# Hybrid block: attention, gated linear recurrence, mixing and gated feed-forward

A Trainium2 kernel in Tile, and a series of changes to it. Each change is traced through the code, then its result is given.

The kernel streams weight matrices from DRAM through the three-slot tag `"raw"`, splits them on ScalarE and VectorE into a rounded high part and a remainder, and multiplies them on TensorE into the PSUM pools `accp` and `auxp`, four banks each. The main loop walks `items`: it prepares an item `AHEAD` steps early, multiplies the current one, and advances generators held in `evacs`, `turns` and `lanes`. The generators `attention` and `recurrence` run in `lanes`, one stage per step, between the matmuls of the projection blocks. `recurrence` fills the matrix `at` from a diagonal and from levels of doubling width, and `Wide` blocks with `by7` steps use sums of operands to save products. Under `tc.manual_schedule()` the written order gives each engine its stream, and Tile adds the semaphores and the waits for slots.

## The inputs

The reference program's inputs, by name, type and shape:

~~~text
x: float32 [1, 256, 2048]
w_in: float32 [1, 2048, 17408]
w_attn_branch: float32 [1, 1024, 2048]
w_hgrn_branch: float32 [1, 1024, 2048]
w_mix_out: float32 [1, 2048, 2048]
hgrn_lower_bounds: float32 [2, 1024]
hgrn_norm_gain: float32 [1, 1024]
norm_mix_pre: float32 [1, 2048]
norm_mix_post: float32 [1, 2048]
w_ffn_gate_up: float32 [1, 2048, 11264]
w_ffn_down: float32 [1, 5632, 2048]
norm_ffn_pre: float32 [1, 2048]
norm_ffn_post: float32 [1, 2048]
~~~

## The kernel

This version passes the check below. Parts that the changes do not touch are left out, as marked.

~~~python
from collections import deque
from contextlib import ExitStack
from itertools import product
import numpy as np
import concourse.bacc as bacc
import concourse.bass as bass
import concourse.tile as tile
from concourse import mybir
from concourse._compat import with_exitstack
from concourse.bass_utils import run_bass_kernel_spmd
from concourse.masks import make_identity
F32 = mybir.dt.float32
F32R = mybir.dt.float32r
I32 = mybir.dt.int32
AF = mybir.ActivationFunctionType
OP = mybir.AluOpType
P = 128
S = 256
D = 2048
KD = D // P
FF = 5632
KF = FF // P
HD = 128
HW = 1024
EPS = 1e-6
QSCALE = HD ** -0.5
LEVELS = (1, 2, 4, 8, 16, 32)
COL_Q, COL_K, COL_V = 0, 3072, 6144
COL_QR, COL_FR, COL_IR, COL_GR = 9216, 10240, 11264, 12288
COL_GA, COL_GB = 13312, 15360
H7 = (0, 1, 2)
PLAIN = [(m, 0) for m in range(KD // 2)]
GATE_UP = [(3, 0), (4, 0), (0, 1), (5, 0), (1, 1), (6, 0), (2, 1), (7, 0)]
MIX = [
    [(2, 0), (3, 0), (4, 0), (0, 1), (5, 0), (6, 0), (1, 1), (7, 0)],
    [(2, 0), (3, 0), (0, 1), (4, 0), (1, 1), (5, 0), (6, 0), (7, 0)],
]
GATE_UP4 = [(4, 0), (5, 0), (0, 2), (1, 1), (6, 0), (2, 2), (3, 1), (7, 0)]
PLACE = (0, 2, 1, 3)
DOWN = [[(m, m in by7) for m in range(KF // 2)] for by7 in (range(4, 20, 3), range(3, 19, 3))]
N_F, N_RAW, N_SPLIT, AHEAD, WARM, BRIDGE = 15, 3, 3, 2, 8, 6
class Block:
    def __init__(self, kind, w, nk, col, xs, evac, pre=None, mid=None, post=None):
        self.kind, self.w, self.nk, self.col = kind, w, nk, col
        self.xs, self.evac = xs, evac
        self.pre, self.mid, self.post = pre, mid, post
        self.per = 4 if kind == "W" else 2
        self.width = 1024 // self.per
        self.steps = nk // self.per
        self.banks = None
class Wide:
    def __init__(self, w, cols, order, xs, seven, evac, flip, prep=None, pre=None, mid=None,
                 turn=None, halves=False):
        self.w, self.cols, self.order, self.xs, self.seven = w, cols, order, xs, seven
        self.evac, self.flip, self.prep, self.pre, self.mid = evac, flip, prep, pre, mid
        self.turn, self.halves, self.post = turn, halves, None
        self.last7 = max((i for i, (m, s) in enumerate(order) if s), default=None)
        self.bank, self.open, self.rest = {}, set(), None
class Joined:
    def __init__(self, first, second):
        self.parts, self.n = (first, second), first.shape[-1]
    def __getitem__(self, at):
        rows, c = at
        if c.stop <= self.n:
            return self.parts[0][rows, c]
        return self.parts[1][rows, c.start - self.n : c.stop - self.n]
@with_exitstack
def tile_hybrid_block(ctx: ExitStack, tc: tile.TileContext, t, out):
    nc = tc.nc
    PSUM = bass.MemoryType.PSUM
    cpool = ctx.enter_context(tc.tile_pool(name="cpool", bufs=1, reuse_waits="tile"))
    stream = ctx.enter_context(tc.tile_pool(name="stream", bufs=1, reuse_waits="tile"))
    rpool = ctx.enter_context(tc.tile_pool(name="rpool", bufs=1, reuse_waits="tile"))
    hpool = ctx.enter_context(tc.tile_pool(name="hpool", bufs=1, reuse_waits="tile"))
    accp = ctx.enter_context(tc.tile_pool(name="accp", bufs=4, space=PSUM))
    auxp = ctx.enter_context(tc.tile_pool(name="auxp", bufs=4, space=PSUM))
    ctx.enter_context(tc.manual_schedule())
    serial = [0]
    def nm(s):
        serial[0] += 1
        return f"{s}_{serial[0]}"
    def rslot(s):
        return rpool.tile([P, 1024], F32R, tag="r", bufs=16, name=nm(s))
    def hslot(s):
        return hpool.tile([P, 2, 512], F32, tag="h", bufs=4, name=nm(s))
    def aux():
        return auxp.tile([P, 512], F32, tag="aux", name=nm("aux"))
    def acc_bank():
        return accp.tile([P, 512], F32, tag="acc", name=nm("acc"))
    def p3(s, dtype, n, bufs, tag=None):
        return wide_pool[-1].tile([P, n], dtype, tag=tag or s, bufs=bufs, name=nm(s))
    def small(s, n=8, bufs=6):
        return cpool.tile([P, n], F32, tag=f"small{n}", bufs=bufs, name=nm(s))
    def mm(ps, lhsT, rhs, start, stop):
        nc.tensor.matmul(ps, lhsT, rhs, start=start, stop=stop, skip_group_check=True)
    def rsqrt_mean(dst, ss, n, bias=None):
        w = ss.shape[-1]
# ... lines 98 to 107 left out
        nc.vector.scalar_tensor_tensor(
            out=dst, in0=a, scalar=1.5, in1=y, op0=OP.add, op1=OP.mult
        )
    warm = cpool.tile([P, 512], mybir.dt.bfloat16, name="warm")
    nc.vector.memset(warm, 0.0)
    ones = cpool.tile([P, P], F32, name="ones")
    nc.gpsimd.memset(ones, 1.0)
    onesr = cpool.tile([P, P], F32R, name="onesr")
    nc.vector.tensor_copy(onesr, ones)
    ident = cpool.tile([P, P], F32, name="ident")
    make_identity(nc, ident)
    eps = cpool.tile([P, 16], F32, name="eps")
    nc.gpsimd.memset(eps[:, 0:1], EPS)
    nc.gpsimd.memset(eps[:, 1:2], -0.5 * EPS)
    rowg = cpool.tile([48, P], F32, name="rowg")
    nc.scalar.dma_start(rowg[0:16], t["norm_mix_pre"][0].rearrange("(a p) -> a p", p=P))
    nc.gpsimd.dma_start(rowg[16:32], t["norm_ffn_pre"][0].rearrange("(a p) -> a p", p=P))
    nc.gpsimd.dma_start(
        rowg[32:48], t["hgrn_lower_bounds"].rearrange("l (a p) -> (l a) p", p=P)
    )
    nc.scalar.preload_act_table_set("natural_log_exp_and_others")
    colg = cpool.tile([P, 48], F32, name="colg")
    r1c = cpool.tile([P, 2], F32, name="r1c")
    rzc = cpool.tile([P, 2], F32, name="rzc")
    r2c = cpool.tile([P, 2], F32, name="r2c")
    r3c = cpool.tile([P, 2], F32, name="r3c")
    rowb = cpool.tile([P, S], F32, name="rowb")
    dram = ctx.enter_context(
        tc.tile_pool(name="dram", bufs=1, space=bass.MemoryType.DRAM, reuse_waits="tile")
    )
    ph1 = ExitStack()
    kp = ph1.enter_context(tc.tile_pool(name="kp", bufs=1, reuse_waits="tile"))
    amask = kp.tile([P, 2, 512], F32, name="amask")
    lmask = kp.tile([P, len(LEVELS), 64], F32, name="lmask")
    tabs = kp.tile([P, 4, S], F32, name="tabs")
    lb = kp.tile([P, 120], F32, name="lb")[:, :8]
    lb1 = kp.tile([P, 8], F32, name="lb1")
    ph0 = ExitStack()
    wide_pool = [ph0.enter_context(tc.tile_pool(name="p0", bufs=1, reuse_waits="tile"))]
    cs = wide_pool[0].tile([P, 2, S], F32, name="cs")
    gainr = wide_pool[0].tile([P, HW], F32, name="gainr")
    fp = []
    def fslot(s):
        return fp[0].tile([P, 1024], F32, tag="f", bufs=N_F, name=nm(s))
    def ptile(s):
        pool, n = (wide_pool[-1], 2) if wide_pool else (fp[0], 5)
        return pool.tile([P, 512], F32, tag="p", bufs=n, name=nm(s))
    def end_phase0():
        flush(evacs)
        ph0.close()
        wide_pool.pop()
        fp.append(ph1.enter_context(tc.tile_pool(name="fp", bufs=1, reuse_waits="tile")))
        attnT.append(Split("attnT", 8))
        recT.append(Split("recT", 8))
# ... lines 162 to 164 left out
    def add(*args, **kw):
        b = Block(*args, **kw)
        blocks.append(b)
        for c in range(b.steps):
# ... lines 169 to 172 left out
            chunks.append([b, c, None, None, None])
    def add_wide(w, nk, col, xs, ev, post=None):
        for i in range(2):
            add("W", w, nk, col + 256 * i, xs, both_halves(ev, i), post=post if i == 0 else None)
    def both_halves(ev, i):
        def go(banks):
            s = ptile("sum").rearrange("p (h t) -> p h t", h=2)
            for n, ps in enumerate(banks):
                nc.scalar.activation(s[:, n, :], ps[:, S:], AF.Copy)
            for n, ps in enumerate(banks):
                nc.vector.tensor_add(s[:, n, :], ps[:, :S], s[:, n, :])
            yield from ev(i, s)
        return go
    def add_wide_block(*args, **kw):
        b = Wide(*args, **kw)
        wides.append(b)
        for i in range(len(b.order)):
            n = len(steps)
            slots.append(lambda n=n: load_wide(n))
            items.append((steps, n, len(slots) - 1))
            steps.append([b, i, None, None])
    def load_upto(n):
        while loaded[0] <= min(n, len(slots) - 1):
            slots[loaded[0]]()
            loaded[0] += 1
    def raw_slot():
        return stream.tile([P, 2048], F32, tag="raw", bufs=N_RAW, name=nm("raw"))
# ... lines 200 to 210 left out
    def load_wide(n, pieces=None):
        b, i = steps[n][:2]
        m, by7 = b.order[i]
        if steps[n][2] is None:
            steps[n][2] = raw_slot()
        if by7 == 2:
            pieces = ((0, (1,)), (1, (0, 1)))
        raw = steps[n][2]
        for g, ks in pieces or ((0, (0, 1)), (1, (0, 1))):
            at = g * 1024 + ks[0] * 512
            src = b.w[
                (2 * m + ks[0]) * P : (2 * m + ks[-1] + 1) * P, b.cols[g] : b.cols[g] + 512
            ]
            nc.sync.dma_start(
                raw[:, at : at + 512 * len(ks)].rearrange("p (k c) -> p k c", k=len(ks)),
                src.rearrange("(k p) c -> p k c", p=P),
            )
    pre, pre_in = {}, {}
    def weight_sums(jobs):
        for n in jobs:
            x = fp[0].tile([P, 2048], F32, tag="pre", bufs=1, name=nm("pre"))
            b, i = steps[n][:2]
            m = b.order[i][0]
            for g in range(2):
                nc.sync.dma_start(
                    x[:, g * 1024 : (g + 1) * 1024].rearrange("p (k c) -> p k c", k=2),
                    b.w[2 * m * P : (2 * m + 2) * P, b.cols[g] : b.cols[g] + 512]
                    .rearrange("(k p) c -> p k c", p=P),
                )
            for _ in range(4):
                yield
            r = [x[:, q * 512 : (q + 1) * 512] for q in range(4)]
            nc.vector.tensor_sub(r[2], r[2], r[0])
            nc.vector.tensor_sub(r[0], r[1], r[0])
            yield
            nc.vector.tensor_add(r[1], r[1], r[2])
            nc.vector.tensor_sub(r[3], r[3], r[1])
            yield
            pre[n] = dram.tile([P, 2048], F32, name=nm("presum"))
            nc.scalar.dma_start(pre[n], x)
            yield
    def fetch_sums(i):
        if i < len(items) and items[i][0] is steps:
            n = items[i][1]
            if n in pre:
                pre_in[n] = [rslot("s").bitcast(F32) for _ in range(2)]
                for h in range(2):
                    nc.sync.dma_start(pre_in[n][h], pre[n][:, h * 1024 : (h + 1) * 1024])
    def ahead_of_time():
        if fp and back:
            advance(back)
    def split(i):
        if i < len(items):
            kind, n = items[i][:2]
            (split_wide if kind is steps else split_chunk)(n)
    def prepare(i):
        split(i + AHEAD)
        fetch_sums(i + AHEAD + 2)
        if i + AHEAD < len(items):
            load_upto(items[i + AHEAD][2] + N_RAW)
    def multiply(i):
        kind, n = items[i][:2]
        if kind is chunks:
            multiply_chunk(n)
            return
        b, c = steps[n][:2]
        def between():
            if b.mid:
                b.mid(c)
                prepare(i)
            advance_lanes()
        multiply_wide(n, between=between)
    def wslot():
        return stream.tile([P, 2048], F32R, tag="w", bufs=N_SPLIT, name=nm("w"))
    def split_chunk(j):
        raw, w = chunks[j][2], wslot()
        chunks[j][3:] = wh, wl = w[:, :1024], w[:, 1024:]
        nc.scalar.activation(wh, raw, AF.Copy)
        nc.vector.tensor_sub(wl, raw, wh.bitcast(F32))
    def split_first(n, at):
        b, i, raw = steps[n][:3]
        if steps[n][3] is None:
# ... lines 293 to 297 left out
    def multiply_chunk(j, sides=(0, 1)):
# ... lines 299 to 302 left out
        for s in sides:
            if s == 1 and c == 0 and b.mid:
                b.mid()
            for kk in range(b.per):
                k = b.per * c + kk
                first, last = k == 0, k == b.nk - 1
                xh, xl, both = b.xs(k)
                if b.kind == "N":
                    ps = b.banks[s]
                    sh, sl = (x[:, s * P : (s + 1) * P] for x in (xh, xl))
                    mm(ps, sh, wh[:, kk, :], first, False)
                    mm(ps, sh, wl[:, kk, :], False, False)
                    mm(ps, sl, wh[:, kk, :], False, last)
                    continue
                h, l = (w[:, kk, s * P : (s + 1) * P] for w in (wh, wl))
                pair = [(b.banks[s], h, both), (b.banks[s][:, :S], l, xh)]
                for i, (ps, x, y) in enumerate(pair if k % 2 == 0 else pair[::-1]):
                    mm(ps, x, y, first and i == 0, last and i == 1)
    def split_wide(n):
        b, i, raw = steps[n][:3]
        m, by7 = b.order[i]
        prep = b.prep(m, by7) if b.prep else iter(())
        next(prep, None)
        if (b, i) == spare:
            hi = p3("spare", F32R, 2048, 1, "sum")
            lo = Joined(p3("spare", F32R, 1536, 4, "d"), p3("spare", F32R, 512, 4, "d"))
            nc.scalar.activation(hi, raw, AF.Copy)
            for c in (slice(0, 1536), slice(1536, 2048)):
                nc.vector.tensor_sub(lo[:, c], raw[:, c], hi[:, c].bitcast(F32))
            steps[n][3] = hi, lo
            return
        hi, lo = wslot(), p3("wl", F32R, 2048, 3)
        if not by7:
            for c in (slice(0, 1024), slice(1024, 2048)) if b.halves else (slice(0, 2048),):
                nc.scalar.activation(hi[:, c], raw[:, c], AF.Copy)
                next(prep, None)
                nc.vector.tensor_sub(lo[:, c], raw[:, c], hi[:, c].bitcast(F32))
            steps[n][3] = hi, lo
            return
        d = raw[:, 512:]
        if by7 == 2:
            for c, x in zip((slice(0, 1024), slice(1024, 2048)), pre_in.pop(n)):
                nc.scalar.activation(hi[:, c], x, AF.Copy)
                nc.vector.tensor_sub(lo[:, c], x, hi[:, c].bitcast(F32))
            dhi, dlo = p3("dh", F32R, 1536, 4, "d"), p3("dl", F32R, 1536, 4, "d")
            nc.scalar.activation(dhi, d, AF.Copy)
            nc.vector.tensor_sub(dlo, d, dhi.bitcast(F32))
            steps[n][3] = hi, lo, dhi, dlo
            return
        s = p3("sum", F32, 2048, 1)
        nc.vector.tensor_sub(
            s[:, :1024].rearrange("p (a c) -> p a c", a=2),
            raw[:, 512:1536].rearrange("p (a c) -> p a c", a=2),
            raw[:, None, :512].to_broadcast([P, 2, 512]),
        )
        nc.scalar.activation(hi[:, :1024], s[:, :1024], AF.Copy)
        nc.vector.tensor_add(s[:, 1024:1536], raw[:, 512:1024], s[:, 512:1024])
        nc.vector.tensor_sub(s[:, 1536:], raw[:, 1536:], s[:, 1024:1536])
        nc.scalar.activation(hi[:, 1024:], s[:, 1024:], AF.Copy)
        next(prep, None)
        dhi, dlo = p3("dh", F32R, 1536, 4, "d"), p3("dl", F32R, 1536, 4, "d")
        nc.scalar.activation(dhi, d, AF.Copy)
        for c in (slice(0, 1024), slice(1024, 2048)):
            nc.vector.tensor_sub(lo[:, c], s[:, c], hi[:, c].bitcast(F32))
        next(prep, None)
        nc.vector.tensor_sub(dlo, d, dhi.bitcast(F32))
        steps[n][3] = hi, lo, dhi, dlo
    def multiply_wide(n, sides=(0, 1), groups=(0, 1), between=lambda: None):
        b, i = steps[n][:2]
        m, by7 = b.order[i]
        def bank(key, side):
            if key not in b.bank:
                b.bank[key] = acc_bank() if b.flip != (side == 1) else aux()
            return b.bank[key]
        def prod(key, x, w, j, last=False):
            ps = bank(key, 0 if type(key) is tuple else 1)
            wh, wl = (v[:, j * 512 : (j + 1) * 512] for v in w)
            mm(ps, x[0], wh, key not in b.open, False)
            mm(ps, x[0], wl, False, False)
            mm(ps, x[1], wh, False, last)
            b.open.add(key)
        def act_of(s, k):
            return [x[:, s * P : (s + 1) * P] for x in b.xs(2 * m + k)[:2]]
# ... lines 386 to 402 left out
        def by_raw():
            prod((0, 1), act_of(0, 1), d, 2)
            prod((0, 0), sums(3), d, 0)
            prod("p1", act_of(0, 0), d, 1, last)
        def by_sums():
            prod("p6", sums(1), t, at[2], last)
            prod("p5", sums(0), t, at[1], last)
            prod("p7", sums(2), t, at[0], last)
            prod((1, 1), act_of(1, 1), t, at[3])
# ... lines 412 to 437 left out
    def sums_of(dst):
        return lambda n: (dst[:, 0, n, :], dst[:, 1, n, :])
# ... lines 440 to 452 left out
    class Split:
        def __init__(self, s, nk, slot=rslot):
            self.flat = [slot(s) for _ in range(nk // 2)]
            self.slots = [x.rearrange("p (k z t) -> p k z t", k=2, z=2) for x in self.flat]
            self.there = set()
        def __call__(self, k):
            x = self.slots[k // 2]
            both = self.flat[k // 2][:, k % 2 * 512 : k % 2 * 512 + 512]
            return x[:, k % 2, 0, :], x[:, k % 2, 1, :], both
        def f32(self, k):
            return self(k)[0].bitcast(F32)
        def put(self, n, src):
            self.high(n, src)
            self.low(n, src)
        def high(self, n, src):
            nc.scalar.activation(self.slots[n][:, :, 0, :], src, AF.Copy)
        def low(self, n, src):
            x = self.slots[n]
            nc.vector.tensor_sub(x[:, :, 1, :], src, x[:, :, 0, :].bitcast(F32))
            self.there.add(n)
        def after(self, q):
            def x(k):
                while k // 2 not in self.there:
                    advance(q)
                return self(k)
            return x
        def turned(self, src, n0, n):
            for i in range(n):
# ... lines 481 to 488 left out
                yield
    def transpose_in(src, gcol, dst, c, apart=False):
        ps = []
        for k in (2 * c, 2 * c + 1):
# ... lines 493 to 495 left out
            for b in range(2):
# ... lines 497 to 500 left out
                )
        def high(kk):
            k = 2 * c + kk
            nc.scalar.activation(dst(k)[0], ps[kk], AF.Copy, scale=gcol[:, k : k + 1])
        def low(kk):
            k = 2 * c + kk
            nc.vector.scalar_tensor_tensor(
                out=dst(k)[1], in0=ps[kk], scalar=gcol[:, k : k + 1],
                in1=dst.f32(k), op0=OP.mult, op1=OP.subtract,
            )
        if apart:
            return high, low
        high(0), high(1), low(0), low(1)
    def row_broadcast(dst, rc):
        ds = [small("diag", P, 2) for _ in range(2)]
        for b in range(2):
            nc.vector.tensor_scalar(ds[b], ident, rc[:, b : b + 1], None, op0=OP.mult)
        yield
        yield
        yield
        ps = aux()
        for b in range(2):
            mm(ps[:, b * P : (b + 1) * P], ones[:, :P], ds[b], True, True)
        yield
        nc.scalar.activation(dst, ps[:, :S], AF.Copy)
    def by_rows(row, n):
        return row[:, None, :].to_broadcast([P, n, S])
    evacs, turns, lanes, queue = deque(), deque(), [deque(), deque()], deque()
    back = deque()
    ready = set()
    def advance(q):
        if q:
            try:
                next(q[0])
            except StopIteration:
                q.popleft()
                return
    def flush(q):
        while q:
            advance(q)
    def advance_lanes():
        for lane in lanes:
            if not lane and queue:
                lane.append(queue.popleft())
            advance(lane)
    def flush_lanes():
        while queue or any(lanes):
            advance_lanes()
    xt = [hslot("x") for _ in range(4)]
    xv = t["x"][0].rearrange("(b p) c -> p b c", p=P)
    xT = Split("xT", KD)
    def load_x(j, lo=0, hi=512):
        nc.sync.dma_start(xt[j][:, :, lo:hi], xv[:, :, j * 512 + lo : j * 512 + hi])
    def sumsq(dst, pieces):
# ... lines 555 to 561 left out
    def add_parts(dst, ss):
        nc.vector.tensor_reduce(
            dst, ss.rearrange("p (b j) -> p b j", b=2), op=OP.add, axis=mybir.AxisListType.X
        )
# ... lines 566 to 607 left out
    def keep_warm(n):
        ps = aux()
        for _ in range(n):
            mm(ps, warm[:, :P], warm, True, True)
# ... lines 612 to 627 left out
    def more_x(c):
        if 0 < c < KD // 2 - 1:
            transpose_in(xt, colg, xT, c + 1)
        if c == 2:
            lanes[1].append(pair_sums(xT, x7, lambda: rslot("so")))
    fT, qT, gN, iN = {}, {}, {}, {}
    def evac_f(half):
# ... lines 635 to 650 left out
        return ev
    def evac_qr(half, then=None):
        def ev(i, src):
            if i == 0:
                qT[half] = fslot("q").rearrange("p (h t) -> p h t", h=4)
            d = qT[half][:, 2 * i : 2 * i + 2, :]
            s = ptile("sig").rearrange("p (h t) -> p h t", h=2)
            nc.vector.tensor_mul(d, src, by_rows(rowb, 2))
            nc.scalar.activation(s, d, AF.Sigmoid)
            yield
            nc.vector.tensor_mul(d, d, s)
            if i == 1 and then:
                then()
        return ev
# ... lines 665 to 677 left out
    def stored(names, func):
        def ev(b):
            def then(key, src):
# ... lines 681 to 683 left out
                if names[g] not in waits:
                    waits[names[g]] = dram.tile([S, 512], F32, name=nm("waits"))
# ... lines 686 to 688 left out
    def evac_i(b):
        def then(key, src):
            s, g = key
            if s == 0:
                iN[g] = hslot("v")
            nc.scalar.activation(iN[g][:, s, :], src, AF.Copy, scale=r1c[:, s : s + 1])
        return totals(b, then)
# ... lines 696 to 706 left out
    def nslot(s):
        return fslot(s).rearrange("p (b c) -> p b c", b=2)
    def fetch(dst, key, rows, **sizes):
        nc.sync.dma_start(dst, waits[key].rearrange(rows, **sizes))
    def fetch_values(half):
        for g in range(3):
            vN[half, g] = nslot("v")
            fetch(vN[half, g], ("v", g, half), "(j two) c -> j two c", two=2)
    def fetch_gate(key, slot):
        def go():
            gates[key] = slot("gate")
            fetch(gates[key], key, "(b p) c -> p b c", p=P)
        return go
# ... lines 720 to 745 left out
    def attention(half, h):
        o = None
        for par in range(2):
            own = slice(par * P, (par + 1) * P)
            ps = aux()
            for g in range(3):
                q, k = qkT["q", half, g], qkT["k", half, g]
                if g == 0:
                    mm(ps[:, :S], q[:, h, own], k[:, h, :], True, True)
                else:
                    mm(ps[:, P * (g + 1) : P * (g + 2)], q[:, h, own], k[:, h, own], True, True)
            yield
            p = ptile("p")
            m = small("m")
            nc.vector.tensor_tensor_reduce(
                out=p, in0=ps, in1=amask[:, par, :], scale=1.0, scalar=3e38,
                op0=OP.add, op1=OP.min, accum_out=m[:, 0:1],
            )
            nc.scalar.activation(p, p, AF.Exp, scale=-1.0, bias=m[:, 0:1], accum_out=m[:, 1:2])
            yield
            nc.vector.reciprocal(m[:, 2:3], m[:, 1:2])
            nc.vector.tensor_scalar(p, p, m[:, 2:3], None, op0=OP.mult)
            yield
            yield
            ps = aux()
            for c in range(4):
                cols = slice(c * P, (c + 1) * P)
                nc.tensor.transpose(ps[:, cols], p[:, cols], ident)
            yield
            pt = ptile("pt")
            nc.scalar.activation(pt, ps, AF.Copy)
            yield
            if o is None:
                o = aux()
            for c in range(4):
                v = vN[half, max(c - 1, 0)][:, c if c < 2 else par, h * P : (h + 1) * P]
                mm(o[:, own], v, pt[:, c * P : (c + 1) * P], c == 0, c == 3)
            yield
        hi, lo, _ = attnT[0](4 * half + h)
        ov = o[:, :S].rearrange("p (two j) -> p two j", two=2)
        nc.scalar.activation(hi.rearrange("p (j two) -> p two j", two=2), ov, AF.Copy)
        nc.vector.tensor_sub(
            lo.rearrange("p (j two) -> p two j", two=2), ov,
            attnT[0].f32(4 * half + h).rearrange("p (j two) -> p two j", two=2),
        )
        yield
    def recurrence(half):
        q, f, g = qT[half], fT[half], gN[half]
        q = q.rearrange("p h t -> p (h t)")
        f = f.rearrange("p h t -> p (h t)")
        def spans(x, w):
            return x.rearrange("p (n w) -> p n w", w=w)
        kk, at, ends = (fslot(n) for n in ("kk", "at", "end"))
        hl = fp[0].tile([P, 1024], F32R, tag="f", bufs=N_F, name=nm("hl"))
        hl = [(hl[:, :512], hl[:, 512:])]
        nc.gpsimd.memset(at, 0.0)
        nc.scalar.preload_act_table_set("natural_log_exp_and_others")
        nc.vector.tensor_scalar(kk, f, -1.0, 1.0, op0=OP.mult, op1=OP.add)
        used, end = 0, f
        def high(c, n):
            nc.scalar.activation(hl[c][0], ends[:, n * 512 : (n + 1) * 512], AF.Copy)
        def low(c, n):
            nc.vector.tensor_sub(
                hl[c][1], ends[:, n * 512 : (n + 1) * 512], hl[c][0].bitcast(F32)
            )
        def added(c):
            ps = aux()
            for n in range(2):
                mm(ps, onesr, hl[c][n], n == 0, n == 1)
            return ps
        def on_diagonal(c, ps):
            nc.vector.copy_predicated(
                at[:, c * 512 : (c + 1) * 512].rearrange("p (e t) -> p e t", e=4),
                ident[:, None, :].to_broadcast([P, 4, P]).bitcast(I32),
                ps.rearrange("p (e t) -> p e t", e=4),
            )
        yield
        nc.vector.tensor_mul(ends, q, kk)
        high(0, 0)
        yield
        hl.append([fp[0].tile([P, 512], F32R, tag="p", bufs=5, name=nm("hl")) for _ in range(2)])
        low(0, 0)
        high(1, 1)
        nc.vector.tensor_mul(q, q, f)
        yield
        first = added(0)
        low(1, 1)
        nc.vector.tensor_mul(ends[:, 512:], spans(q, 2)[:, :, 1], spans(kk, 2)[:, :, 0])
        yield
        on_diagonal(0, first)
        second = added(1)
        high(0, 1)
        yield
        low(0, 1)
        on_diagonal(1, second)
        yield
        for lev, w in enumerate(LEVELS):
            rows = P - w if w > 8 else P
            ps = aux() if w > 1 else added(0)
            for e in range(8) if w > 1 else ():
                es = slice(e * P, (e + 1) * P)
                mm(
                    spans(ps[:rows, e * 64 : (e + 1) * 64], w), kk[:, e * P : e * P + rows],
                    spans(q[:, es], 2 * w)[:, :, w:], True, True,
                )
            yield
            if w < 32:
                nc.vector.copy_predicated(
                    at[:rows].rearrange("p (e n w) -> p e n w", e=8, w=2 * w)[:, :, :, w:],
                    lmask[:rows, lev, :].rearrange("p (n w) -> p n w", w=w)[:, None, :, :]
                    .to_broadcast([rows, 8, 64 // w, w]).bitcast(I32),
                    ps[:rows].rearrange("p (e n w) -> p e n w", e=8, w=w),
                )
            for n in range(2) if w == 32 else ():
                nc.scalar.activation(
                    at[64 * n : 64 * n + 32].rearrange("p (e n w) -> p e n w", e=8, w=w)[:, :, 2 * n + 1, :],
                    ps[64 * n : 64 * n + 32].rearrange("p (e n w) -> p e n w", e=8, w=w)[:, :, n, :],
                    AF.Copy,
                )
            n = 1024 // (2 * w)
            end = spans(end, 2)
            for x, l, r in ((kk, slice(0, w), 1), (q, slice(w, 2 * w), 0)):
                y = spans(x, 2 * w)[:, :, l]
                nc.vector.tensor_mul(y, y, end[:, :, r : r + 1].to_broadcast([P, n, w]))
            new = ends[:, used : used + n]
            used += n
            nc.vector.tensor_mul(new, end[:, :, 0], end[:, :, 1])
            end = new
            yield
            yield
        qe, ke = (x.rearrange("p (e c t) -> p e c t", e=8, c=2) for x in (q, kk))
        ps = aux()
        for e in range(8):
            mm(ps[:64, e * 64 : (e + 1) * 64], ke[:, e, 0, :], qe[:, e, 1, :], True, True)
        yield
        nc.scalar.activation(
            at.rearrange("p (e t) -> p e t", e=8)[:64, :, 64:],
            ps[:64].rearrange("p (e t) -> p e t", e=8), AF.Copy,
        )
        end = spans(end, 2)
        for x, c in ((ke, 0), (qe, 1)):
            nc.vector.tensor_mul(
                x[:, :, c, :], x[:, :, c, :],
                end[:, :, 1 - c : 2 - c].to_broadcast([P, 8, 64]),
            )
        yield
        yield
        ps = aux()
        qh, kh = (x.rearrange("p (h t) -> p h t", h=4) for x in (q, kk))
        for h in range(4):
# ... lines 896 to 943 left out
    def evac_gate(key):
        def go(banks):
            d = gates[key] = hslot("gate")
            for i in range(2):
                nc.scalar.activation(
                    d[:, i, :], banks[i], AF.Sigmoid, scale=r1c[:, i : i + 1]
                )
                yield
        return go
    yT = []
    part = {}
    def evac_rec_branch(j):
        def go(banks):
            part[j] = rslot("part").bitcast(F32).rearrange("p (b c) -> p b c", b=2)
            for i in range(2):
                nc.vector.tensor_mul(part[j][:, i, :], banks[i], gates["r", j][:, i, :])
                yield
        return go
    def evac_attn_branch(j):
        def go(banks):
            if not yT:
                yT.append(Split("yT", KD))
            y = gates["a", j]
            for i in range(2):
                nc.vector.tensor_mul(y[:, i, :], banks[i], y[:, i, :])
                nc.vector.tensor_add(y[:, i, :], y[:, i, :], part[j][:, i, :])
                yield
            turns.append(yT[0].turned(y, 2 * j, 2))
        return go
# ... lines 973 to 987 left out
    def mix_sum(j, i, b):
        f = b.rest[i, j % 2]
        nc.vector.tensor_add(f, b.bank[i, j % 2], f)
    def mix_square(j, i, b):
        sq = zss[0][:, 4 * i + j : 4 * i + j + 1]
        nc.scalar.activation(ptile("junk"), b.rest[i, j % 2], AF.Square, accum_out=sq)
# ... lines 994 to 1000 left out
    def evac_mix(b):
# ... lines 1002 to 1005 left out
        for j, i in parts:
            mix_square(j, i, b)
            mix_gain(j, i, b)
            yield
    def residual(j, lo=0, hi=512, sides=(0, 1), spread=True):
        if j not in h_t:
            h_t[j] = hslot("h")
        h = h_t[j]
        for i in sides:
# ... lines 1015 to 1018 left out
            else:
                nc.vector.scalar_tensor_tensor(
                    out=h[:, i, lo:hi], in0=z, scalar=r, in1=x, op0=OP.mult, op1=OP.add
                )
    def residual_of(m, sides=(0, 1), spread=True):
        residual(m // 2, m % 2 * 256, m % 2 * 256 + 256, sides, spread)
    def turn_side(m, s):
# ... lines 1026 to 1045 left out
    def mix_to_ffn(i):
        n, b = items[i][1], steps[items[i][1]][0]
        def mix(s, g, which=(0, 1)):
            for k in which:
                multiply_wide(n + k, (s,), (g,))
        def norm(s, base):
            rsqrt_mean(rzc[:, s : s + 1], zss[0][:, 4 * s + 3 : 4 * s + 4], D, base)
        def ffn(m, s, between=lambda: None):
            multiply_wide(n + 2 + m, (s,), (0,))
            between()
            multiply_wide(n + 2 + m, (s,), (1,))
        def turn(m, s):
            return lambda: turn_side(m, s)
# ... lines 1059 to 1126 left out
    def end_phase1():
        ph1.close()
        p3 = ctx.enter_context(tc.tile_pool(name="p3", bufs=1, reuse_waits="tile"))
        wide_pool.append(p3)
    def eslot(s="e"):
        return p3(s, F32, 512, 6, "e")
    act_t, h7 = [], {}
    def turn_act(u):
# ... lines 1135 to 1145 left out
        act_t.append(dram.tile([P, 1024], F32, name=nm("acts")))
        nc.scalar.dma_start(act_t[-1], x)
    act_in, prepared = [], [0]
    def fetch_act(upto):
        while len(act_in) <= min(upto, 2 * len(act_t) - 1, KF // 2 - 1):
            x = rslot("act").bitcast(F32)
            nc.sync.dma_start(x, act_t[len(act_in) % (KF // 4)])
            act_in.append(x.rearrange("p (k t) -> p k t", k=4))
# ... lines 1154 to 1176 left out
    def begin_down():
        nc.scalar.preload_act_table_set("natural_log_exp_and_others")
        fss.append(small("fss"))
        for j in range(2):
# ... lines 1181 to 1184 left out
            )
    def prep_act(m, by7):
        q = prepared[0] // 2
        prepared[0] += 1
# ... lines 1189 to 1201 left out
    def act(k):
        return parts_of[k // 2](k % 2)
    def down_sum(j, i, b):
        f = b.rest[i, j % 2]
        nc.vector.tensor_add(f, b.bank[i, j % 2], f)
    def down_square(j, i, b):
        sq, r2 = fss[0][:, 4 * i + j : 4 * i + j + 1], r2c[:, i : i + 1]
        nc.scalar.activation(ptile("junk"), b.rest[i, j % 2], AF.Square, scale=r2, accum_out=sq)
# ... lines 1210 to 1235 left out
    def finish(i, j):
# ... lines 1237 to 1243 left out
        sq, r3 = fss[0][:, 4 * i + 3 : 4 * i + 4], r3c[:, i : i + 1]
        def store(j, lo=0, hi=512, eng=nc.sync):
            z = fz[j][:, i, lo:hi]
            nc.vector.scalar_tensor_tensor(
                out=z, in0=z, scalar=r3, in1=h_t[j][:, i, lo:hi], op0=OP.mult, op1=OP.add
            )
            eng.dma_start(out[0, i * P : (i + 1) * P, j * 512 + lo : j * 512 + hi], z)
        rsqrt_mean(r3, sq, D, bases[i])
        store(0, 0, 128)
        store(0, 128, 512, nc.scalar)
        store(1)
        store(2, eng=nc.scalar)
        store(3)
    w_in = t["w_in"][0]
    def start_recurrence():
        lanes[0].append(recurrence(0))
        lanes[0].append(recurrence(1))
    def start_attention(half):
        def go():
            queue.extend(attention(half, h) for h in range(4))
        return go
    def begin_branches():
        while ("rec", 1) not in ready:
            advance_lanes()
    def begin_wides():
        flush(lanes[0])
        flush(evacs)
        while 1 not in h7:
            advance(lanes[1])
    def more_y(c):
        if c == 3:
            lanes[1].append(y_sums())
    def y_sums():
        while not {0, 1} <= yT[0].there:
            yield
        yield from pair_sums(yT[0], y7, lambda: rslot("so"), (0, 1))
    def make_room(c):
        if c == 2:
            flush(evacs)
            flush(back)
            end_phase1()
# ... lines 1285 to 1291 left out
    early += [("i", "i", COL_IR, 512)]
    for n, (k0, k1, col, step) in enumerate(early):
        ev = {"i": evac_i, "g": evac_g}.get(k0) or stored(
            (k0, k1), AF.Copy if k0[0] == "v" else AF.Sigmoid
        )
        add_wide_block(w_in, (col, col + step), GATE_UP if n else PLAIN, xT,
                       lambda m: x7[m], ev, n % 2 == 0, mid=more_x if n == 0 else None, halves=n == 0)
    for half in range(2):
        add_wide(w_in, KD, COL_FR + 512 * half, xT, evac_f(half),
                 post=(lambda c: end_phase0() if c == 2 else None) if half == 0 else None)
    for half in range(2):
        add_wide(w_in, KD, COL_QR + 512 * half, xT,
                 evac_qr(half, start_recurrence if half == 1 else None))
    for half in range(2):
        for g in range(3):
            c = 1024 * g + 512 * half
            add_wide(w_in, KD, COL_Q + c, xT, evac_rope(("q", half, g), 0))
            if g == 2:
                items_pre[len(chunks)] = lambda half=half: fetch_values(half)
            add_wide(w_in, KD, COL_K + c, xT, evac_rope(("k", half, g), 2,
                     start_attention(half) if g == 2 else None))
    for j in range(6):
        key, slot = (("r", j), nslot) if j < 4 else (("a", j - 4), hslot)
        items_pre[len(chunks) + 12 + 2 * j] = fetch_gate(key, slot)
    for j in range(2, 4):
        add("N", w_in, KD, COL_GA + 512 * j, xT, evac_gate(("a", j)))
    for j in range(4):
        add("N", t["w_hgrn_branch"][0], 8, 512 * j, lambda k: recT[0](k), evac_rec_branch(j),
            pre=begin_branches if j == 0 else None)
    for j in range(4):
        add("N", t["w_attn_branch"][0], 8, 512 * j, lambda k: attnT[0](k), evac_attn_branch(j),
            pre=flush_lanes if j == 0 else None, post={0: make_room, 1: more_y}.get(j))
    for j in range(2):
        last_mix = len(wides)
        add_wide_block(t["w_mix_out"][0], (1024 * j, 1024 * j + 512), MIX[j],
                       lambda k: yT[0].after(turns)(k), lambda m: y7[m], evac_mix, j == 0,
                       pre=begin_mix if j == 0 else None)
        if j == 0:
            wides[-1].post = lambda c: flush(turns) if c == 1 else None
    together = len(items) - 2
    w = t["w_ffn_gate_up"][0]
    spare = None
    add_wide_block(w, (0, FF), PLAIN, lambda k: hT[0](k), None, evac_first, True, mid=more_h)
    spare = wides[-1], 0
    for j in range(1, 11):
        add_wide_block(w, (512 * j, FF + 512 * j), GATE_UP4, lambda k: hT[0](k),
                       lambda m: h7[m], evac_ffn, j % 2 == 0,
                       pre=begin_wides if j == 1 else None, turn=1)
    for j in range(2):
        add_wide_block(t["w_ffn_down"][0], (1024 * j, 1024 * j + 512), DOWN[j], act,
                       lambda m: a7[m], evac_down, j % 2 == 0, prep=prep_act,
                       pre=begin_down if j == 0 else None, turn=3 if j == 0 else None)
    wides[-3].post = lambda c: fetch_act(c // 2) if c in (1, 3) else None
    back.append(
        weight_sums([n for n, (b, i, *_) in enumerate(steps) if b.order[i][1] == 2])
    )
    load_x(0, 0, 256)
    load_wide(0, ((0, (0,)), (0, (1,))))
    load_x(0, 256, 512)
    load_wide(0, ((1, (0,)), (1, (1,))))
    loaded[0] = 1
    for j in range(1, 4):
# ... lines 1354 to 1359 left out
    for i in range(len(items)):
        kind, n, _ = items[i]
        b, c = kind[n][:2]
        wide = kind is steps
        if wide:
            now[0] = b
        if c == 0 and b.pre:
# ... lines 1367 to 1369 left out
        if together <= i < together + 5:
# ... lines 1371 to 1373 left out
            continue
        if not (wide and b.mid):
            prepare(i)
        if i >= len(items) - 3:
            continue
        multiply(i)
        if b.post:
            b.post(c)
        if wide and c == b.last7:
            gather(b)
        advance(evacs)
        if wide and c == b.turn:
            flush(evacs)
            turn_act(turns.popleft())
        for _ in range(2):
            if turns and type(turns[0]) is not list:
                advance(turns)
        advance_lanes()
        if not wide:
            ahead_of_time()
        if c == (len(b.order) if wide else b.steps) - 1:
            evacs.append(b.evac(b if wide else b.banks))
            if wide:
                advance(evacs)
    flush(evacs)
    last = len(steps) - 1
    for g in range(2):
        for i in (last - 2, last - 1):
# ... lines 1402 to 1409 left out
_INS = [
# ... lines 1411 to 1435 left out
def kernel(**inputs):
# ... lines 1437 to 1443 left out
    for name, a in arrays.items():
        args[name] = nc.dram_tensor(
            f"in_{name}", a.shape, mybir.dt.from_np(a.dtype), kind="ExternalInput"
        ).ap()
    out = nc.dram_tensor("out_0_dram", (1, S, D), F32, kind="ExternalOutput").ap()
# ... lines 1449 to 1453 left out
~~~

## The check

Each version is built for the chip and then run in the instruction-level simulator with its race detector on. The run must end, and the outputs must be finite and agree with the reference within bounds. A version can fail by a data race (a PSUM bank conflict among them), a semaphore race, a deadlock, NaN or inf, wrong values, a read of memory that it has not written, or a refusal by the build. The simulator fills memory that was never written with NaN and refuses most reads of bytes that still belong to an earlier tile. Tile gives a tile its slot at its first write; tiles of one tag take their slots in the order in which the code first writes them, while other ready work may be reordered; a deadlock over slots is found when the kernel is built.

## Change 1, to the kernel above

~~~diff
--- before.py
+++ after.py
@@ -840,21 +840,20 @@
         on_diagonal(1, second)
         yield
         for lev, w in enumerate(LEVELS):
-            rows = P - w if w > 8 else P
             ps = aux() if w > 1 else added(0)
             for e in range(8) if w > 1 else ():
                 es = slice(e * P, (e + 1) * P)
                 mm(
-                    spans(ps[:rows, e * 64 : (e + 1) * 64], w), kk[:, e * P : e * P + rows],
+                    spans(ps[: P - w, e * 64 : (e + 1) * 64], w), kk[:, e * P : (e + 1) * P - w],
                     spans(q[:, es], 2 * w)[:, :, w:], True, True,
                 )
             yield
             if w < 32:
                 nc.vector.copy_predicated(
-                    at[:rows].rearrange("p (e n w) -> p e n w", e=8, w=2 * w)[:, :, :, w:],
-                    lmask[:rows, lev, :].rearrange("p (n w) -> p n w", w=w)[:, None, :, :]
-                    .to_broadcast([rows, 8, 64 // w, w]).bitcast(I32),
-                    ps[:rows].rearrange("p (e n w) -> p e n w", e=8, w=w),
+                    at[: P - w].rearrange("p (e n w) -> p e n w", e=8, w=2 * w)[:, :, :, w:],
+                    lmask[: P - w, lev, :].rearrange("p (n w) -> p n w", w=w)[:, None, :, :]
+                    .to_broadcast([P - w, 8, 64 // w, w]).bitcast(I32),
+                    ps[: P - w].rearrange("p (e n w) -> p e n w", e=8, w=w),
                 )
             for n in range(2) if w == 32 else ():
                 nc.scalar.activation(
~~~

The change drops `rows` in `recurrence` and limits the level products, the `lmask` selection and the writes into `at` to the first `P - w` partitions at every level. Two things are to be checked: whether `lmask` selects nothing in the last `w` partitions at any level, and whether every partition of `ps` that is read has been written by matmuls with `P - w` stationary columns.

At level `w` the loop pairs the halves of blocks of `2 * w` tokens: `(kk, slice(0, w), 1), (q, slice(w, 2 * w), 0)` carries keys of lower halves and queries of upper halves. Partitions of `at` are keys, so the last key of a level is P - w - 1: 126, 125, 123, 119, 111 and 95. The last `w` partitions form an upper half, whose inner pairs belong to smaller levels and to the diagonal. `lmask` has no pair to select there, and `at` keeps its memset zeros or earlier entries. Levels 16 and 32 had these bounds already.

For `w == 1`, `added(0)` has 128 stationary columns and writes all partitions of 512 columns; 127 are read. For 2, 4, 8 and 16 the matmuls write 126, 124, 120 and 112 partitions, eight times 64 columns, and `copy_predicated` reads `ps[: P - w]`, the same ones. For 32 they write 96, and the two activations read 0 to 31 and 64 to 95. Every element read was written by this tile's own matmuls.

Verdict: it passes the check.

Result: the version passed the check.

## Change 2, on top of change 1

~~~diff
--- before.py
+++ after.py
@@ -789,58 +789,53 @@
             attnT[0].f32(4 * half + h).rearrange("p (j two) -> p two j", two=2),
         )
         yield
+    def rounded():
+        x = fp[0].tile([P, 1024], F32R, tag="f", bufs=N_F, name=nm("hl"))
+        return x[:, :512], x[:, 512:]
     def recurrence(half):
         q, f, g = qT[half], fT[half], gN[half]
         q = q.rearrange("p h t -> p (h t)")
         f = f.rearrange("p h t -> p (h t)")
         def spans(x, w):
             return x.rearrange("p (n w) -> p n w", w=w)
-        kk, at, ends = (fslot(n) for n in ("kk", "at", "end"))
-        hl = fp[0].tile([P, 1024], F32R, tag="f", bufs=N_F, name=nm("hl"))
-        hl = [(hl[:, :512], hl[:, 512:])]
+        kk, at, x = fslot("kk"), fslot("at"), fslot("x")
         nc.gpsimd.memset(at, 0.0)
         nc.scalar.preload_act_table_set("natural_log_exp_and_others")
         nc.vector.tensor_scalar(kk, f, -1.0, 1.0, op0=OP.mult, op1=OP.add)
-        used, end = 0, f
-        def high(c, n):
-            nc.scalar.activation(hl[c][0], ends[:, n * 512 : (n + 1) * 512], AF.Copy)
-        def low(c, n):
-            nc.vector.tensor_sub(
-                hl[c][1], ends[:, n * 512 : (n + 1) * 512], hl[c][0].bitcast(F32)
-            )
-        def added(c):
+        ends, used, end = fslot("end"), 0, f
+        yield
+        nc.vector.tensor_mul(x, q, kk)
+        yield
+        nc.vector.tensor_mul(q, q, f)
+        y = ends[:, 512:]
+        nc.vector.tensor_mul(y, spans(q, 2)[:, :, 1], spans(kk, 2)[:, :, 0])
+        yield
+        for c in range(2):
+            es = slice(c * 512, (c + 1) * 512)
+            xh, xl = rounded()
+            nc.scalar.activation(xh, x[:, es], AF.Copy)
+            yield
+            nc.vector.tensor_sub(xl, x[:, es], xh.bitcast(F32))
+            yield
             ps = aux()
-            for n in range(2):
-                mm(ps, onesr, hl[c][n], n == 0, n == 1)
-            return ps
-        def on_diagonal(c, ps):
+            mm(ps, onesr, xh, True, False)
+            mm(ps, onesr, xl, False, True)
+            yield
             nc.vector.copy_predicated(
-                at[:, c * 512 : (c + 1) * 512].rearrange("p (e t) -> p e t", e=4),
+                at[:, es].rearrange("p (e t) -> p e t", e=4),
                 ident[:, None, :].to_broadcast([P, 4, P]).bitcast(I32),
                 ps.rearrange("p (e t) -> p e t", e=4),
             )
-        yield
-        nc.vector.tensor_mul(ends, q, kk)
-        high(0, 0)
-        yield
-        hl.append([fp[0].tile([P, 512], F32R, tag="p", bufs=5, name=nm("hl")) for _ in range(2)])
-        low(0, 0)
-        high(1, 1)
-        nc.vector.tensor_mul(q, q, f)
-        yield
-        first = added(0)
-        low(1, 1)
-        nc.vector.tensor_mul(ends[:, 512:], spans(q, 2)[:, :, 1], spans(kk, 2)[:, :, 0])
-        yield
-        on_diagonal(0, first)
-        second = added(1)
-        high(0, 1)
-        yield
-        low(0, 1)
-        on_diagonal(1, second)
+        yh, yl = rounded()
+        nc.scalar.activation(yh, y, AF.Copy)
+        yield
+        nc.vector.tensor_sub(yl, y, yh.bitcast(F32))
         yield
         for lev, w in enumerate(LEVELS):
-            ps = aux() if w > 1 else added(0)
+            ps = aux()
+            if w == 1:
+                mm(ps, onesr, yh, True, False)
+                mm(ps, onesr, yl, False, True)
             for e in range(8) if w > 1 else ():
                 es = slice(e * P, (e + 1) * P)
                 mm(
~~~

The change replaces the reused `hl` buffers of `recurrence` with a separate tile from `rounded()` for each rounded pair, and keeps the product of `q` and `kk` in its own tile `x`. Two things are to be checked: whether the `N_F` slots of tag `"f"` cover the added tiles without a circular wait, and whether `y` stays intact in `ends[:, 512:]` until `yh` and `yl` are made.

Tag `"f"` has `N_F` = 15 slots. `recurrence` now holds `kk`, `at`, `x` and `ends` when it calls `rounded()`; `q` and `f` make six. `recurrence(1)` stands in `lanes[0]` behind `recurrence(0)`, whose printed part alone takes 32 of the 48 chunk steps of half 0's q and k blocks; with its left-out stages as well, it opens among that half's tiles: three `vN` from `nslot` and six `qkT` of [P, 4, 256] (`"h"` has 4 slots, and `xT`, `recT` and `attnT` fill the 16 of `"r"`). 6 + 3 + 6 is 15; the first `xh` is the sixteenth.

`nc.scalar.activation(xh, x[:, es], AF.Copy)` waits for a slot. The recurrence's six are freed by its own later stages. The other nine are freed by `attention(0, 3)`, whose `AF.Exp` stands behind this activation on ScalarE, a strict FIFO by the Trainium skill's PSUM page. The splits that would empty `"raw"` stand there too. The circle is closed.

`y` itself is safe: level 1 writes `ends[:, :512]`, and the next `new` starts at 512, after `yl`.

Verdict: it deadlocks.

Result: the version deadlocked.

~~~text
DeadlockException: Deadlock detected!
Tile hl_696_4921 (needed by I-4922, InstActivation from kernel.py::816) is waiting for a slot of tag 'f' of pool 'fp' (bufs=15); all of that tag's slots are held by at_683_4833, end_685_4838, f_462_3037, kk_682_4832, q_506_3431, qk_533_3639, qk_562_3856, qk_589_4090, qk_615_4323, qk_643_4559, qk_679_4807, v_658_4657, v_659_4659, v_660_4661, x_684_4834.
Tile raw_692_4895 (needed by I-4896, InstDMACopy from kernel.py::207) is waiting for a slot of tag 'raw' of pool 'stream' (bufs=3); all of that tag's slots are held by raw_670_4724, raw_675_4781, raw_687_4844.
If the tiles on a line above must be live at the same time, raise bufs= for their tag or give some of them another tag.
  line 1443, in kernel: with tile.TileContext(nc) as tc:
~~~

## Change 3, to the kernel above

~~~diff
--- before.py
+++ after.py
@@ -35,7 +35,8 @@
     [(2, 0), (3, 0), (4, 0), (0, 1), (5, 0), (6, 0), (1, 1), (7, 0)],
     [(2, 0), (3, 0), (0, 1), (4, 0), (1, 1), (5, 0), (6, 0), (7, 0)],
 ]
-GATE_UP4 = [(4, 0), (5, 0), (0, 2), (1, 1), (6, 0), (2, 2), (3, 1), (7, 0)]
+GATE_UP3 = [(3, 0), (4, 0), (0, 2), (5, 0), (1, 1), (6, 0), (2, 2), (7, 0)]
+GATE_UP4 = [(4, 0), (5, 0), (0, 2), (6, 0), (1, 1), (2, 2), (3, 1), (7, 0)]
 PLACE = (0, 2, 1, 3)
 DOWN = [[(m, m in by7) for m in range(KF // 2)] for by7 in (range(4, 20, 3), range(3, 19, 3))]
 N_F, N_RAW, N_SPLIT, AHEAD, WARM, BRIDGE = 15, 3, 3, 2, 8, 6
@@ -111,9 +112,8 @@
     warm = cpool.tile([P, 512], mybir.dt.bfloat16, name="warm")
     nc.vector.memset(warm, 0.0)
     ones = cpool.tile([P, P], F32, name="ones")
+    onesr = cpool.tile([P, P], F32R, name="onesr")
     nc.gpsimd.memset(ones, 1.0)
-    onesr = cpool.tile([P, P], F32R, name="onesr")
-    nc.vector.tensor_copy(onesr, ones)
     ident = cpool.tile([P, P], F32, name="ident")
     make_identity(nc, ident)
     eps = cpool.tile([P, 16], F32, name="eps")
@@ -257,7 +257,7 @@
                 for h in range(2):
                     nc.sync.dma_start(pre_in[n][h], pre[n][:, h * 1024 : (h + 1) * 1024])
     def ahead_of_time():
-        if fp and back:
+        if fp and back and not hold[0]:
             advance(back)
     def split(i):
         if i < len(items):
@@ -526,7 +526,7 @@
     def by_rows(row, n):
         return row[:, None, :].to_broadcast([P, n, S])
     evacs, turns, lanes, queue = deque(), deque(), [deque(), deque()], deque()
-    back = deque()
+    back, hold = deque(), [False]
     ready = set()
     def advance(q):
         if q:
@@ -799,7 +799,9 @@
         hl = fp[0].tile([P, 1024], F32R, tag="f", bufs=N_F, name=nm("hl"))
         hl = [(hl[:, :512], hl[:, 512:])]
         nc.gpsimd.memset(at, 0.0)
-        nc.scalar.preload_act_table_set("natural_log_exp_and_others")
+        hold[0] = True
+        if half == 0:
+            nc.vector.tensor_copy(onesr, ones)
         nc.vector.tensor_scalar(kk, f, -1.0, 1.0, op0=OP.mult, op1=OP.add)
         used, end = 0, f
         def high(c, n):
@@ -826,18 +828,21 @@
         hl.append([fp[0].tile([P, 512], F32R, tag="p", bufs=5, name=nm("hl")) for _ in range(2)])
         low(0, 0)
         high(1, 1)
+        yield
         nc.vector.tensor_mul(q, q, f)
+        low(1, 1)
         yield
         first = added(0)
-        low(1, 1)
         nc.vector.tensor_mul(ends[:, 512:], spans(q, 2)[:, :, 1], spans(kk, 2)[:, :, 0])
         yield
+        second = added(1)
         on_diagonal(0, first)
-        second = added(1)
         high(0, 1)
         yield
+        on_diagonal(1, second)
         low(0, 1)
-        on_diagonal(1, second)
+        hold[0] = False
+        yield
         yield
         for lev, w in enumerate(LEVELS):
             rows = P - w if w > 8 else P
@@ -871,6 +876,8 @@
             used += n
             nc.vector.tensor_mul(new, end[:, :, 0], end[:, :, 1])
             end = new
+            if w == 8 and half == 0:
+                nc.scalar.preload_act_table_set("natural_log_exp_and_others")
             yield
             yield
         qe, ke = (x.rearrange("p (e c t) -> p e c t", e=8, c=2) for x in (q, kk))
@@ -1255,9 +1262,8 @@
         store(2, eng=nc.scalar)
         store(3)
     w_in = t["w_in"][0]
-    def start_recurrence():
-        lanes[0].append(recurrence(0))
-        lanes[0].append(recurrence(1))
+    def start_recurrence(half):
+        return lambda: lanes[0].append(recurrence(half))
     def start_attention(half):
         def go():
             queue.extend(attention(half, h) for h in range(4))
@@ -1301,7 +1307,7 @@
                  post=(lambda c: end_phase0() if c == 2 else None) if half == 0 else None)
     for half in range(2):
         add_wide(w_in, KD, COL_QR + 512 * half, xT,
-                 evac_qr(half, start_recurrence if half == 1 else None))
+                 evac_qr(half, start_recurrence(half)))
     for half in range(2):
         for g in range(3):
             c = 1024 * g + 512 * half
@@ -1334,7 +1340,7 @@
     add_wide_block(w, (0, FF), PLAIN, lambda k: hT[0](k), None, evac_first, True, mid=more_h)
     spare = wides[-1], 0
     for j in range(1, 11):
-        add_wide_block(w, (512 * j, FF + 512 * j), GATE_UP4, lambda k: hT[0](k),
+        add_wide_block(w, (512 * j, FF + 512 * j), GATE_UP4 if j > 1 else GATE_UP3, lambda k: hT[0](k),
                        lambda m: h7[m], evac_ffn, j % 2 == 0,
                        pre=begin_wides if j == 1 else None, turn=1)
     for j in range(2):
~~~

The change starts each `recurrence` after its own `evac_qr`, reorders its opening, delays `onesr` and the table preload, pauses `back` through `hold`, and reorders the gate-up steps. Two things are to be checked: whether three successive `by7` steps of `GATE_UP4` can share the four `"d"` slots without a circular wait, and whether `recurrence(0)` and `evac_qr(1)` get their `"f"` and `"p"` slots without one.

In `GATE_UP4` `by7` steps stand at indices 2, 4, 5 and 6. Each takes two `"d"` slots; those of step 2 are freed by `multiply(2)`, so the four slots then hold steps 4 and 5. With `AHEAD` 2, `prepare(4)` writes the split of step 6 before `multiply(4)`, and its `dhi` waits for the slots that `multiply(4)` reads. Those matmuls need nothing written behind the wait: step 4 was split in `prepare(2)`, its banks lie in `b.bank` since the plain steps and step 2, and `flush(evacs)` and `turn_act` came after step 1. TensorE goes on and frees them. In `GATE_UP3` the indices are 2, 4 and 6, so step 6 waits only for `multiply(2)`, written earlier.

`recurrence(0)` opens after `evac_qr(0)`. Its `kk`, `at`, `ends` and `hl`, with two `fT` and two `qT`, are 8 tiles for 15 `"f"` slots; the q and k evacuations queue behind `evac_qr(1)` in `evacs`. Of five `"p"` slots `hl` holds two, and `evac_qr(1)` uses `sum` and `sig`, two at a time. Neither waits for the other. `flush(back)` in `make_room` ignores `hold`, so every weight sum is still made.

Verdict: it passes the check.

Result: the version passed the check.
